# A change to a kernel

A Trainium2 kernel in raw Bass. Each change is traced through the code before it is run; then its result is given, and at the end why.

## The inputs

From the reference program:

~~~python
D_MODEL = 1024
BATCH = 1
SEQ = 256
DEPTH = 2
GRID_W = 64
CTX_LEN = 256
N_MIXERS = 3
CHUNK = 64
EPS = 1e-6
ALPHA = (2 * DEPTH) ** 0.25
BETA = (8 * DEPTH) ** -0.25
M_INNER = 2 * D_MODEL
M_HEADS = 4
M_DV = M_INNER // M_HEADS
M_DQK = M_DV // 2
M_CONV = 3
A_HEADS = 8
A_QLORA = 384
A_KVLORA = 256
A_DNOPE = 128
A_DROPE = 64
A_DV = 128
ROPE_BASE = 10000.0
Q_BLOCK = 128
G_HEADS = 4
G_DK = D_MODEL // (2 * G_HEADS)
G_DV = D_MODEL // G_HEADS
G_RANK = 16
G_TAU = 16.0
FFN_DIM = 2816
FFN_CONV = 3
D_MIX = D_MODEL
N_MIXERS_2 = 4
GROUP_W = D_MIX // N_MIXERS_2
N_PARTS = 10
D_IN = N_PARTS * GROUP_W
CONV_A_K = 31
DIFF_HEADS = 4
DIFF_DQK = GROUP_W // (2 * DIFF_HEADS)
DIFF_DV = 2 * DIFF_DQK
ROPE_HALF = DIFF_DQK // 2
CHUNK_2 = 128
SG_GROUPS = 4
SG_DIM = GROUP_W // SG_GROUPS
CONV_D_K = 3
D_FF = 4 * D_MODEL
_drawn_inputs = setup_inputs
def setup_inputs(seed=0):
    out = dict(first_inputs(seed))
    for name, value in second_inputs(seed + 1).items():
        if name != "x":
            out[name + "_2"] = value
    return out
def setup_inputs(seed=0):
    import zlib
    import numpy as np
    out = dict(_drawn_inputs(seed))
    spreads = {}
    factors = {'ada_b': 3.916,
     'ffn_conv_b': 8.0,
     'm_conv_b': 6.625,
     'm_norm_g': 8.0,
     'a_w_dq': 8.0,
     'a_q_norm': 8.0,
     'a_w_uq': 8.0,
     'a_w_dkv': 4.399,
     'a_kv_norm': 8.0,
     'a_w_ukv': 3.143,
     'a_w_out': 4.073,
     'conv_a_b_2': 8.0,
     'ln_a_g_2': 7.239,
     'ln_a_b_2': 64.0,
     'lam_q1_2': 3.938,
     'lam_k1_2': 5.672,
     'lam_q2_2': 8.0,
     'lam_k2_2': 8.0,
     'subln_g_2': 7.194,
     'sg_ln_g_2': 7.737,
     'sg_ln_b_2': 64.0,
     'sg_b_2': 7.562,
     'norm2_g_2': 3.477}
    for name, (base, spread) in spreads.items():
        noise = np.random.default_rng([zlib.crc32(name.encode()), seed]).standard_normal(out[name].shape)
        drawn = base * np.exp(spread * noise) if base else spread * noise
        out[name] = jnp.asarray(drawn.astype(out[name].dtype))
    for name, factor in factors.items():
        out[name] = (out[name] * factor).astype(out[name].dtype)
    return out
~~~

## The kernel

This version passes the check below. Parts that the changes do not touch are left out, as marked.

~~~python
import math
from contextlib import ExitStack
import numpy as np
import concourse.bass as bass
from concourse import mybir
F32 = mybir.dt.float32
F32R = mybir.dt.float32r
ALU = mybir.AluOpType
ACT = mybir.ActivationFunctionType
AX_X = mybir.AxisListType.X
P = 128
D = 1024
DT = D // P
CTX = 256
T = 512
LAT = slice(CTX, T)
EPS = 1e-6
ALPHA = 4 ** 0.25
NH = 4
FFN_T = 22
# ... lines 21 to 23 left out
UNIT = 1024
# ... lines 25 to 30 left out
DIFF_SCALE = 32 ** -0.5
ADA_PACE = {"og": (1, 1), "up": (0, 1), "v": (1, 1), "qk": (1, 1), "mo": (1, 1), "f1": (0, 1), "z0": (0, 1), "z1": (0, 1),
# ... lines 33 to 51 left out
def plan():
# ... lines 53 to 106 left out
    for u, (ph, g, c, _, _) in enumerate(units):
        count, every = ADA_PACE.get(ph.name, ADA_PACE.get(ph.name[:2], (1, 2)))
        if u < RING or (u - ph.u0) % every or (todo and todo[0] >= 2 * ADA_LAYER and u < mout + 6):
            continue
        for _ in range(min(count, len(todo))):
# ... lines 112 to 121 left out
def dotted_before(name):
    return sum(u < LIN[name].u0 for u, _ in ADA_MACS)
BLOCK_MACS = sum(f < 2 * ADA_LAYER for _, f in ADA_MACS)
# ... lines 125 to 130 stand in the diff
        out[name] = at
        at += n
    return out, at
# ... lines 134 to 142 left out
def score_span(b):
    return (0, slice(b * CTX, (b + 1) * CTX)) if b < 2 else (b - 1, slice(0, T))
# ... lines 145 to 147 left out
def two_stacks(nc, A):
    with ExitStack() as ctx:
        def sb(name, shape, dt=F32, stack=ctx):
            return stack.enter_context(nc.sbuf_tensor(name, shape, dt))
        sems = {}
        def sem(name):
            if name not in sems:
                sems[name] = ctx.enter_context(nc.semaphore(name))
            return sems[name]
# ... lines 157 to 159 left out
        ada_ring = sb("ada_ring", [P, ADA_RING, D])
        ada_junk = sb("ada_junk", [P, D])
        crow = sb("crow", [P, 2, D])
        mod_dot = sb("mod_dot", [P, 2, 48, 2])
        ones = sb("ones", [P, P])
        ident = sb("ident", [P, P])
        vec1 = sb("vec1", [P, NV1])
# ... lines 167 to 172 stand in the diff
        xv = sb("xv", [P, 16 * T])
        X = xv[:, 0:8 * T].rearrange("p (t n) -> p t n", n=T)
        TMP = xv[:, 8 * T:16 * T].rearrange("p (t n) -> p t n", n=T)
        V = xv[:, :].rearrange("p (s e) -> p s e", e=4 * T)
        MEAN, RSTD = TMP[:, 6], TMP[:, 7]
# ... lines 178 to 215 left out
        with ExitStack() as st:
# ... lines 217 to 222 left out
            with ExitStack() as inner:
# ... lines 224 to 233 left out
                vm = sb("vm", [P, 4, D], F32, inner)
# ... lines 235 to 248 left out
        PS = ctx.enter_context(nc.psum_tensor("PS", [P, 8, T], F32))
# ... lines 250 to 257 left out
        def _(sp):
# ... lines 259 to 262 left out
            for i in (4, 0, 5, 1, 6, 2, 7, 3):
                dst = (xv[:] if i < 4 else qk[:].rearrange("p t n -> p (t n)"))[:, (i % 4) * 2 * UNIT:(i % 4 + 1) * 2 * UNIT]
                sp.dma_start(dst, A["ada0"][i]).then_inc(sem(f"ada0_in{i}"), 16)
# ... lines 266 to 282 left out
        def _(pool):
# ... lines 284 to 320 left out
            pool.dma_start(crow[:].rearrange("p v k -> p (v k)"), A["crow"][1:2, :].broadcast_to([P, 2 * D])).then_inc(sem("crow_in1"), 16)
# ... lines 322 to 330 left out
            for l in range(2):
                pool.wait_ge(sem("tile_done"), LIN[f"kv{l}"].t0)
                for name, dst, src in (("drope", drope, A["drope"]), ("drot", drot, A["drot"]), ("sgw", sgw, A["sgw"][l])):
                    pool.dma_start(dst[:], src).then_inc(sem("mix_in"), 16)
# ... lines 335 to 338 left out
            pool.dma_start(A["out"], X[:, :, LAT]).then_inc(sem("out_done"), 16)
        @block.tensor
        def _(pe):
# ... lines 342 to 397 left out
            def sum_squares(n, bank, cols, lhs, width):
                for i in range(n):
                    if i == 0:
                        if ncall[0] > 0:
                            pe.wait_ge(sem("var"), ncall[0])
# ... lines 403 to 405 left out
                    pe.matmul(PS[:, bank, cols], lhs, SQ(nsq[0] - 1)[:, 0:width], start=(i == 0), stop=(i == n - 1))\
                        .then_inc(sem("sq_used"), 1)
            def residual_product(name, hi, lo, full, mean, **more):
                r = rng(full)
                linear(name, hi, lo, **more)
                if mean:
                    nacc[0] += 7
                    pe.wait_ge(sem("tiles_added"), nacc[0])
                    pe.matmul(PS[:, 4, r], ones[:], MEAN[:, r], start=True, stop=True).then_inc(sem("xsum"), 1)
                    sum_squares(8, 5, r, ones[:], T if full else CTX)
                else:
                    pe.wait_ge(sem("var"), ncall[0])
                    ncall[0] += 1
                    nsq[0] += 8
                    pe.wait_ge(sem("sq_used"), nsq[0])
                    pe.matmul(PS[:, 5, r], ones[:], RSTD[:, r], start=True, stop=True).then_inc(sem("xsum"), 1)
# ... lines 422 to 478 left out
            def head_scores(h):
# ... lines 480 to 482 left out
                for b in range(4):
                    if h:
                        pe.wait_ge(sem("pv_used"), 4 * h - 4 + (1, 1, 2, 3)[b])
                    bank, cols = score_span(b)
# ... lines 487 to 490 left out
            def turn_weights(h):
                for b in range(4):
# ... lines 493 to 497 left out
                    for s in range(2 if b < 2 else 4):
                        bank, at = ((4, 5, 3, 3)[s], b * P if s < 2 else (s - 2) * CTX + (b - 2) * P)
# ... lines 500 to 595 left out
            for l in range(2):
# ... lines 597 to 603 left out
                def sum_two(first, what):
# ... lines 605 to 607 left out
                    mm.then_inc(sem("xsum"), 1)
# ... lines 609 to 650 left out
                pe.wait_ge(sem("var"), ncall[0])
# ... lines 652 to 662 left out
                def values(h):
# ... lines 664 to 666 left out
                    for c, nks in ([(slice(0, CTX), 2)] if full else []) + [(LAT, 4)]:
# ... lines 668 to 691 left out
        def _(act):
            nsplit, nsq, nsd, chain = [0], [0], [0], [0]
# ... lines 694 to 709 left out
                split_to(LIN[name].u0 + len(LIN[name].groups) * LIN[name].nch + LEAD)
            def square(ap, width):
                if nsq[0] >= 2:
# ... lines 713 to 723 stand in the diff
            for q in range(4):
                ins = act.activation(crow[:, q // 2, (q % 2) * T:(q % 2 + 1) * T], PS[:, q, :], ACT.Silu)
            ins.then_inc(sem("crow"), 1)
# ... lines 727 to 764 left out
            def q_or_k(i, t):
# ... lines 766 to 768 left out
                act.activation(qk[:, i, :], PS[:, t % BANKS, :], ACT.Copy, scale=1.0 if i < 8 else 1.0 / 16)\
                    .then_inc(sem("free_act"), 1)
                if i == 5:
                    act.wait_ge(sem("gate_neg"), 1)
                    act.activation(gates[:, 4:6, :], gates[:, 4:6, :], ACT.Exp).then_inc(sem("gate_exp"), 1)
                    act.wait_ge(sem("gate_exp"), 1)
                    act.activation(gates[:, 4:6, :], gates[:, 4:6, :], ACT.Ln, bias=1.0).then_inc(sem("gate_ln"), 1)
# ... lines 776 to 779 left out
                if i == 13:
                    act.wait_ge(sem("gcol_t"), 1)
                    act.activation(wgt[:, 3872:3904], PS[:, 4, 32:64], ACT.Exp, scale=-1.0).then_inc(sem("floor"), 1)
# ... lines 783 to 791 left out
            def decays(h):
                for i in range(8):
# ... lines 794 to 801 left out
                    act.activation(WD[:, d, lo + first:hi], PS[:, 4 + d, first:hi - lo], ACT.Exp, bias=mneg[:, d, b, h:h + 1])\
                        .then_inc(sem("expw"), 1)
            def head_squares(h):
# ... lines 805 to 810 left out
                act.activation(hrs, hrs, ACT.Sqrt).then_inc(sem("hsd"), 1)
            def head_norm(h):
                act.wait_ge(sem("hrs"), h + 1)
                for b in range(4):
                    act.activation(gated(h, b), gated(h, b), ACT.Identity, scale=hrs[:, b:b + 1]).then_inc(sem("hs_norm"), 1)
            def head_hi(h, banks):
                for e in range(4):
# ... lines 818 to 820 left out
                    act.activation(hs_hi(i), PS[:, banks[e], :], ACT.Identity, scale=vec1[:, g:g + 1]).then_inc(sem("hs_hi"), 1)
            og = LIN["og"]
            for h in range(NH):
# ... lines 824 to 831 left out
                for b in range(4):
                    lo, hi = w_span(b)
                    act.activation(WD[:, 0, lo:hi], WD[:, 0, lo:hi], ACT.Identity, scale=inv[:, 0, b:b + 1]).then_inc(sem("wscale"), 1)
# ... lines 835 to 848 left out
            only_split("mout")
            def ln_squares(full, n):
                r = rng(full)
# ... lines 852 to 858 stand in the diff
                for t in range(8):
                    act.wait_ge(sem("xn"), 8 * n + t + 1)
                    act.activation(X[:, t, r], X[:, t, r], ACT.Identity, bias=vec1[:, V1["ln_b"] + col + t:V1["ln_b"] + col + t + 1])\
                        .then_inc(sem("xb"), 1)
                    if n_h is not None and t:
                        hi_tile(n_h, t - 1, full)
                if n_h is not None:
                    hi_tile(n_h, 7, full)
            def hi_tile(n, t, full):
                r = rng(full)
                act.wait_ge(sem("h_made"), 8 * n + t + 1)
                act.activation(h_hi[:, t, r], TMP[:, t % 4, r], ACT.Copy).then_inc(sem("h_hi"), 1)
            def conv_ffn(tag, full):
                r = rng(full)
                for half in range(2):
                    ph = LIN[f"{tag}in{half}"]
                    split_to(ph.u0 + ph.nch + LEAD)
                    for f in range(11):
                        act.wait_ge(sem("free_dve"), ph.free0 + 2 * f + 1)
                        act.activation(TMP[:, 2 + f % 2, r], TMP[:, f % 2, r], ACT.Silu).then_inc(sem("sg"), 1)
                        split_to(ph.u0 + (f + 2) * ph.nch + LEAD)
                        act.wait_ge(sem("free_dve"), ph.free0 + 2 * f + 2)
                        act.activation(hid_hi[:, f, r], TMP[:, 4 + f % 2, r], ACT.Copy).then_inc(sem("hid_hi"), 1)
                    only_split(f"{tag}out{half}")
            def mlp(tag, full):
                r = rng(full)
                for half in range(2):
                    ph = LIN[f"{tag}in{half}"]
                    base = hid0[tag] + 16 * half
                    def hi(i):
                        act.wait_ge(sem("prod"), base - 44 + i + 1)
                        act.activation(hid_hi[:, i, r], TMP[:, 4 + i % 2, r], ACT.Copy).then_inc(sem("hid_hi"), 1)
                    def relu(i, t):
# ... lines 892 to 894 left out
                        act.activation(TMP[:, i % 2, r], PS[:, t % BANKS, r], ACT.Relu).then_inc(sem("free_act"), 1)
# ... lines 896 to 914 left out
                square(ckv[:, t, :], T)
            def c_hi(i):
                act.wait_ge(sem("c_made"), i + 1)
# ... lines 918 to 924 stand in the diff
            for t in range(3):
# ... lines 926 to 932 stand in the diff
            phase("uqn", copy_to(lambda i: qn[:, i, :], False))
            phase("uqr", copy_to(lambda i: qr[:, i, :], False))
            def att_copy(i):
# ... lines 936 to 938 left out
                dst = TMP[:, 2:4, :].rearrange("p a (b q) -> p (a b) q", q=CTX)[:, :, (i % 2) * P:(i % 2 + 1) * P]
                act.activation(dst, PS[:, 4 + i % 2, :].rearrange("p (s q) -> p s q", s=4), ACT.Copy)\
                    .then_inc(sem("att_pt"), 1)
            def o_hi(h):
                act.wait_ge(sem("att_o"), h + 1)
                act.activation(h_hi[:, h, LAT], PS[:, 2 + h % 2, 0:CTX], ACT.Copy).then_inc(sem("o_hi"), 1)
            only_split("uqr")
            for i in range(16):
                act.wait_ge(sem("att_nb"), i + 1)
                c = 8 * (i % 2)
                act.activation(TMP[:, i % 2, :], PS[:, i % 2, :], ACT.Exp, bias=small[:, 8 + c:9 + c], scale=MLA_SCALE,
                               accum_out=small[:, 9 + c:10 + c]).then_inc(sem("att_e"), 1)
# ... lines 951 to 960 left out
            def squares_behind(name, full):
                ph, r = LIN[name], rng(full)
                for g in range(5):
                    split_to(ph.u0 + min(g + 1, 4) * ph.nch + LEAD)
                    for t in (2 * g - 2, 2 * g - 1) if g else ():
                        act.wait_ge(sem("free_dve"), ph.free0 + t + 1)
# ... lines 967 to 973 stand in the diff
                        ins = act.activation(h_hi[:, t, c], TMP[:, t % 4, c], ACT.Identity,
                                             bias=mod[:, par, 8 * chunk + t, v:v + 1])
                    ins.then_inc(sem("h_hi"), 1)
            ny, item = [0], [16]
            for l in range(2):
# ... lines 979 to 989 left out
                def z_tile(i, t):
# ... lines 991 to 1002 left out
                            square(z[:, 12 + j, r], n)
                    if i == 10:
# ... lines 1005 to 1011 stand in the diff
                            b = V2["sg_ln_b_2"] + 2 * l + j
                            act.activation(z[:, 12 + j, r], z[:, 12 + j, r], ACT.Identity, bias=vec2[:, b:b + 1])\
# ... lines 1014 to 1030 left out
                def y_hi(j):
                    ny[0] += 1
                    act.wait_ge(sem("y_made"), ny[0] - 2 * l - (0 if j in (4, 5) else 2))
                    act.activation(h_hi[:, j, r], TMP[:, (ny[0] - 1) % 4, r], ACT.Copy).then_inc(sem("y_hi"), 1)
                for j in range(2):
                    act.wait_ge(sem("n2_xc"), 4 * l + 2 + j + 1)
# ... lines 1037 to 1043 stand in the diff
                    if ny[0] > 3:
                        act.wait_ge(sem("y_lo"), ny[0] - 3)
                    act.activation(TMP[:, ny[0] % 4, r], conv[:, j, r], ACT.Silu, bias=vec2[:, b:b + 1],
                                   scale=vec2[:, g:g + 1]).then_inc(sem("conv_y"), 1)
                    act.wait_ge(sem("conv_y"), 2 * l + j + 1)
                    ny[0] += 1
                    act.activation(h_hi[:, j, r], TMP[:, (ny[0] - 1) % 4, r], ACT.Copy).then_inc(sem("y_hi"), 1)
# ... lines 1051 to 1062 left out
                for i, (h, s) in enumerate(items):
# ... lines 1064 to 1066 left out
                    for j in range(2):
                        ins = act.activation(probs[:, i % 2, j, 0:nk], PS[:, 2 * (i % 2) + j, 0:nk], ACT.Exp,
                                             bias=small[:, c + j:c + j + 1], scale=DIFF_SCALE,
                                             accum_out=small[:, c + 2 + j:c + 3 + j])
# ... lines 1071 to 1075 left out
                            y_hi(6 + k - 3)
                probs_copy(len(items) - 1)
                item[0] += len(items)
# ... lines 1079 to 1095 stand in the diff
                    s, w = w_slot(u), A["units_width"][u]
                    dve.wait_ge(sem("w_hi"), u + 1)
                    dve.tensor_tensor(w_lo[:, s, 0:w], raw[:, s, 0:w], w_hi[:, s, 0:w].bitcast(F32), ALU.subtract)\
# ... lines 1099 to 1115 left out
            def chained():
                chain[0] += 1
                return chain[0]
            def phase(name, evacuate):
                ph = LIN[name]
                for g in range(len(ph.groups)):
                    split_to(ph.u0 + (g + 1) * ph.nch + LEAD)
                    for m in range(ph.tpg):
# ... lines 1124 to 1140 stand in the diff
                dve.tensor_scalar(MEAN[:, cols], PS[:, 4, cols], 1.0 / count, None, ALU.mult).then_inc(sem("dve_chain"), 1)
                dve.wait_ge(sem("dve_chain"), chained())
            def modulation(layer, lo, hi, nv=2, gains=()):
# ... lines 1144 to 1153 left out
                bias = vec[:, at + lo:at + hi].rearrange("p (m v) -> p m v", v=1).broadcast_to([P, hi - lo, nv])
                dve.tensor_tensor(mod[:, par, lo:hi, 0:nv], sums, bias, ALU.add).then_inc(sem("mod_read"), 1)
                nmod[0] += 1
                dve.wait_ge(sem("mod_read"), nmod[0])
                for chunk in (1, 4):
                    if lo <= 8 * chunk < hi:
                        scale = mod[:, par, 8 * chunk:8 * chunk + 8, 0:nv]
                        dve.tensor_scalar(scale, scale, 1.0, None, ALU.add).then_inc(sem("dve_chain"), 1)
                        dve.wait_ge(sem("dve_chain"), chained())
                        if gains:
                            g = gains[chunk // 3]
                            gain = vec2[:, g:g + 8].rearrange("p (m v) -> p m v", v=1).broadcast_to([P, 8, nv])
                            dve.tensor_tensor(scale, scale, gain, ALU.mult).then_inc(sem("dve_chain"), 1)
                            dve.wait_ge(sem("dve_chain"), chained())
# ... lines 1168 to 1188 left out
            for t in range(8):
                if t % 4 == 0:
                    dve.wait_ge(sem(f"x0_in{t // 4}"), 16)
                for c, v in halves(True):
                    ins = dve.tensor_scalar(MT[:, t, c], MT[:, t, c], scalar(0, 1, t, v), scalar(0, 0, t, v), ALU.mult, ALU.add)
# ... lines 1194 to 1202 left out
            def conv3(dst, src, taps, bias=None, last=None):
                d, s = segments(dst), segments(src)
                if bias is not None:
                    dve.tensor_scalar(dst, src, taps[1], bias, ALU.mult, ALU.add).then_inc(sem("dve_chain"), 1)
                    dve.wait_ge(sem("dve_chain"), chained())
                else:
                    dve.tensor_scalar(dst, src, taps[1], None, ALU.mult).then_inc(sem("dve_chain"), 1)
                    dve.wait_ge(sem("dve_chain"), chained())
                dve.scalar_tensor_tensor(out=d[:, :, 1:], in0=s[:, :, 0:CTX - 1], scalar=taps[0], in1=d[:, :, 1:],
                                         op0=ALU.mult, op1=ALU.add).then_inc(sem("dve_chain"), 1)
                dve.wait_ge(sem("dve_chain"), chained())
# ... lines 1214 to 1217 left out
                else:
                    ins.then_inc(sem("dve_chain"), 1)
                    dve.wait_ge(sem("dve_chain"), chained())
# ... lines 1221 to 1247 left out
            def forget_gates():
# ... lines 1249 to 1253 left out
                dve.tensor_scalar(gates[:, 4:6, :], gates[:, 2:4, :], -1.0, None, ALU.mult).then_inc(sem("dve_chain"), 1)
                dve.wait_ge(sem("dve_chain"), chained())
                dve.tensor_tensor(gates[:, 4:6, :], gates[:, 4:6, :], gates[:, 2:4, :], ALU.min).then_inc(sem("gate_neg"), 1)
            def gate_sums():
                dve.wait_ge(sem("gate_ln"), 1)
                dve.tensor_scalar(gates[:, 2:4, :], gates[:, 2:4, :], 0.0, None, ALU.min).then_inc(sem("dve_chain"), 1)
                dve.wait_ge(sem("dve_chain"), chained())
                dve.tensor_tensor(gates[:, 2:4, :], gates[:, 2:4, :], gates[:, 4:6, :], ALU.subtract)\
                    .then_inc(sem("dve_chain"), 1)
                dve.wait_ge(sem("dve_chain"), chained())
                def scan(dst, src, op, backward):
                    d, s = gates[:, dst, :], gates[:, src, :]
                    if not backward:
                        dve.tensor_tensor_scan(d, s, s, 0.0, op, ALU.bypass).then_inc(sem("dve_chain"), 1)
                        dve.wait_ge(sem("dve_chain"), chained())
                        return
                    dve.tensor_tensor_scan(d[:, 0:CTX][:, ::-1], s[:, 0:CTX][:, ::-1], s[:, 0:CTX][:, ::-1], 0.0, op, ALU.bypass)\
                        .then_inc(sem("dve_chain"), 1)
                    dve.wait_ge(sem("dve_chain"), chained())
                    dve.tensor_tensor_scan(d[:, LAT][:, ::-1], s[:, LAT][:, ::-1], s[:, LAT][:, ::-1], d[:, 0:1], op, ALU.bypass)\
                        .then_inc(sem("dve_chain"), 1)
                    dve.wait_ge(sem("dve_chain"), chained())
# ... lines 1276 to 1281 left out
                dve.tensor_tensor(gates[:, 4:6, :], gates[:, 4:6, :], gates[:, 2:4, :], ALU.add).then_inc(sem("gate_m"), 1)
# ... lines 1283 to 1300 left out
            def head_weights(h):
                for i in range(8):
# ... lines 1303 to 1305 left out
                    bank, cols = score_span(b)
# ... lines 1307 to 1314 left out
                    .then_inc(sem("dve_chain"), 1)
                dve.wait_ge(sem("dve_chain"), chained())
                dve.tensor_tensor(den, den, floor[:, :, :, h], ALU.max).then_inc(sem("dve_chain"), 1)
                dve.wait_ge(sem("dve_chain"), chained())
                dve.reciprocal(inv, den).then_inc(sem("inv"), 1)
                dve.wait_ge(sem("inv"), h + 1)
                for b in range(4):
# ... lines 1322 to 1324 left out
                    dve.scalar_tensor_tensor(out=WD[:, 0, lo + first:hi], in0=WD[:, 1, lo + first:hi], scalar=inv[:, 1, b:b + 1],
                                             in1=WD[:, 0, lo + first:hi], op0=ALU.mult, op1=ALU.add).then_inc(sem("wsum"), 1)
            def head_gated(h):
# ... lines 1328 to 1332 left out
                dve.tensor_scalar(hrs, hsq, 1.0 / T, EPS, ALU.mult, ALU.add).then_inc(sem("hvar"), 1)
                dve.wait_ge(sem("hsd"), h + 1)
                dve.reciprocal(hrs, hrs).then_inc(sem("hrs"), 1)
# ... lines 1336 to 1347 left out
            dve.tensor_scalar(X[:, :, :], X[:, :, :], ALPHA, None, ALU.mult).then_inc(sem("dve_chain"), 1)
            dve.wait_ge(sem("dve_chain"), chained())
            nacc = [0]
            def residual(name, full, par, chunk, adds=None):
                r = rng(full)
                sq0 = nsq_after[nvar[0]] - 8
                def add_tile(i):
# ... lines 1355 to 1357 left out
                    first = X[:, 0, r] if i == 1 else MEAN[:, r]
                    dve.tensor_tensor(MEAN[:, r], first, X[:, i, r], ALU.add).then_inc(sem("tiles_added"), 1)
                    nacc[0] += 1
                def add_square(i):
                    dve.wait_ge(sem("sq_made"), sq0 + i + 1)
                    if i > 1:
                        dve.wait_ge(sem("sq_used"), sq0 + i)
                    n = r.stop - r.start
                    first = SQ(sq0)[:, 0:n] if i == 1 else RSTD[:, r]
                    dve.tensor_tensor(RSTD[:, r], first, SQ(sq0 + i)[:, 0:n], ALU.add)\
                        .then_inc(sem("sq_used"), 2 if i == 1 else 1)
                def evacuate(i, t):
# ... lines 1370 to 1372 left out
                    for c, v in halves(full):
                        ins = dve.scalar_tensor_tensor(out=X[:, i, c], in0=PS[:, t % BANKS, c], scalar=scalar(par, chunk, i, v),
                                                       in1=X[:, i, c], op0=ALU.mult, op1=ALU.add)
# ... lines 1376 to 1385 left out
            def h_lo_tile(n, t, full):
                r = rng(full)
                dve.wait_ge(sem("h_hi"), 8 * n + t + 1)
                dve.tensor_tensor(h_lo[:, t, r], TMP[:, t % 4, r], h_hi[:, t, r].bitcast(F32), ALU.subtract)\
                    .then_inc(sem("h_lo"), 1)
            def layer_norm(n, full, gcol_at, n_h):
                r = rng(full)
# ... lines 1393 to 1399 stand in the diff
                    if n_h is not None and t > 1:
                        h_lo_tile(n_h, t - 2, full)
                if n_h is not None:
                    h_lo_tile(n_h, 6, full)
                    h_lo_tile(n_h, 7, full)
            def conv_ffn(tag, layer, full):
                r = rng(full)
                dve.wait_ge(sem("h_made"), 16 if full else 32)
                dve.tensor_scalar(X[:, :, r], X[:, :, r], ALPHA, None, ALU.mult).then_inc(sem("dve_chain"), 1)
                dve.wait_ge(sem("dve_chain"), chained())
                for half in range(2):
                    ph = LIN[f"{tag}in{half}"]
                    base = hid0[tag] + 11 * half
                    def lo(f):
                        dve.wait_ge(sem("hid_hi"), base + f + 1)
                        dve.tensor_tensor(hid_lo[:, f, r], TMP[:, 4 + f % 2, r], hid_hi[:, f, r].bitcast(F32), ALU.subtract)\
                            .then_inc(sem("hid_lo"), 1)
                    split_to(ph.u0 + ph.nch + LEAD)
                    for f in range(11):
# ... lines 1419 to 1421 left out
                        bias = col(vec1, V1["ffn_conv_b"] + layer * FFN_T + tile)
# ... lines 1423 to 1425 left out
                        conv3(TMP[:, f % 2, r], PS[:, t % BANKS, r], taps, bias, last="free_dve")
# ... lines 1427 to 1433 left out
                        dve.tensor_tensor(TMP[:, 4 + f % 2, r], TMP[:, 2 + f % 2, r], PS[:, (t + 1) % BANKS, r], ALU.mult)\
# ... lines 1435 to 1440 left out
            modulation(1, 16, 48, 1)
            layer_norm(1, True, 8, 2)
            dve.tensor_scalar(X[:, :, LAT], X[:, :, LAT], ALPHA, None, ALU.mult).then_inc(sem("dve_chain"), 1)
# ... lines 1444 to 1450 stand in the diff
                j = i if i < 2 else i - 2
                dve.tensor_tensor(dst[:, j, :], src[:, j, :], hi[:, j, :].bitcast(F32), ALU.subtract).then_inc(sem("c_lo"), 1)
            for t in range(2):
                dve.scalar_tensor_tensor(out=ckv[:, t, :], in0=ckv[:, t, :], scalar=col(vec1, V1["a_kv_norm"] + t),
                                         in1=RSTD, op0=ALU.mult, op1=ALU.mult).then_inc(sem("c_made"), 1)
            c_lo(0)
# ... lines 1457 to 1463 stand in the diff
            for i in (2, 3, 4):
                c_lo(i)
            for name in ("ukv", "uqn", "uqr"):
                only_split(name)
            def rotate(i, n, n0, ap, table, bank):
                dve.wait_ge(sem("rot"), n0 + min(i // 2 * 2 + 2, n))
                tmp = TMP[:, i, 0:CTX]
                dve.tensor_tensor(tmp, PS[:, bank + i // 2, (i % 2) * CTX:(i % 2 + 1) * CTX], table[:, 1, :], ALU.mult)
                dve.tensor_tensor(ap, ap, table[:, 0, :], ALU.mult).then_inc(sem("dve_chain"), 1)
                dve.wait_ge(sem("dve_chain"), chained())
                dve.tensor_tensor(ap, ap, tmp, ALU.add).then_inc(sem("roped"), 1)
            for i in range(5):
                rotate(i, 5, 0, kr[:, LAT] if i == 4 else qr[:, i, :], arope, 4)
            dve.wait_ge(sem("roped"), 5)
            def mla_probs(i):
                c = 8 * (i % 2)
                dve.wait_ge(sem("att_e"), i + 1)
                dve.reciprocal(small[:, 11 + c:12 + c], small[:, 9 + c:10 + c]).then_inc(sem("dve_chain"), 1)
                dve.wait_ge(sem("dve_chain"), chained())
                dve.tensor_scalar(scale_of(i, 0), ident[:], small[:, 11 + c:12 + c], None, ALU.mult)\
                    .then_inc(sem("att_p"), 1)
            def o_lo(h):
                dve.wait_ge(sem("o_hi"), h + 1)
                dve.tensor_tensor(h_lo[:, h, LAT], PS[:, 2 + h % 2, 0:CTX], h_hi[:, h, LAT].bitcast(F32), ALU.subtract)\
                    .then_inc(sem("o_lo"), 1)
            for i in range(16):
                c = 8 * (i % 2)
                dve.wait_ge(sem("att_s"), i + 1)
                dve.tensor_reduce(small[:, 10 + c:11 + c], PS[:, i % 2, :], AX_X, ALU.max).then_inc(sem("dve_chain"), 1)
                dve.wait_ge(sem("dve_chain"), chained())
                dve.tensor_scalar(small[:, 8 + c:9 + c], small[:, 10 + c:11 + c], -MLA_SCALE, None, ALU.mult)\
# ... lines 1495 to 1502 left out
            dve.wait_ge(sem("vec2_in"), 16)
            modulation(2, 0, 48, gains=(V2["norm1_g_2"], V2["norm2_g_2"]))
# ... lines 1505 to 1511 stand in the diff
                        ins = dve.scalar_tensor_tensor(out=h_lo[:, t, c], in0=TMP[:, t % 4, c], scalar=scalar(par, chunk, t, v),
                                                       in1=h_hi[:, t, c].bitcast(F32), op0=ALU.add, op1=ALU.subtract)
                    ins.then_inc(sem("h_lo"), 1)
                for t in range(8):
                    if t >= 4:
                        dve.wait_ge(sem("h_lo"), 8 * n_h + t - 3)
                    for c, v in halves(full):
                        ins = dve.scalar_tensor_tensor(out=TMP[:, t % 4, c], in0=X[:, t, c], scalar=scalar(par, chunk + 1, t, v),
                                                       in1=RSTD[:, c], op0=ALU.mult, op1=ALU.mult)
# ... lines 1521 to 1524 left out
            def mlp(tag, full, par):
                r = rng(full)
                for half in range(2):
                    name = f"{tag}in{half}"
                    base = hid0[tag] + 16 * half
                    def lo(i):
                        dve.wait_ge(sem("hid_hi"), base + i + 1)
                        dve.tensor_tensor(hid_lo[:, i, r], TMP[:, 4 + i % 2, r], hid_hi[:, i, r].bitcast(F32), ALU.subtract)\
                            .then_inc(sem("hid_lo"), 1)
                    def square_relu(i, t):
                        dve.wait_ge(sem("free_act"), LIN[name].free0 + i + 1)
                        dve.wait_ge(sem("hid_lo"), base + i - 1)
                        dve.tensor_tensor(TMP[:, 4 + i % 2, r], TMP[:, i % 2, r], TMP[:, i % 2, r], ALU.mult)\
# ... lines 1538 to 1544 left out
            for l in range(2):
# ... lines 1546 to 1556 left out
                seqs = slice(0, 2) if full else slice(1, 2)
                def gated_linear_unit():
                    dve.memset(glu[:].rearrange("p j s n -> p (j s n)"), 0.0).then_inc(sem("dve_chain"), 1)
                    dve.wait_ge(sem("dve_chain"), chained())
# ... lines 1561 to 1564 left out
                    ins.then_inc(sem("dve_chain"), 1)
                    dve.wait_ge(sem("dve_chain"), chained())
                def tap(k, j):
                    dst, src = segments(conv[:, j, r]), glu[:, j, seqs, k:k + CTX]
                    w = col(vec2, V2["conv_a_w_2"] + (31 * l + k) * 2 + j)
                    if k == 0:
                        ins = dve.tensor_scalar(dst, src, w, col(vec2, V2["conv_a_b_2"] + 2 * l + j), ALU.mult, ALU.add)
                    else:
                        dve.wait_ge(sem("tap"), 60 * l + 2 * k + j - 1)
                        ins = dve.scalar_tensor_tensor(out=dst, in0=src, scalar=w, in1=dst, op0=ALU.mult, op1=ALU.add)
# ... lines 1575 to 1577 left out
                for g in range(len(zp.groups)):
                    split_to(zp.u0 + (g + 1) * zp.nch + LEAD)
                    if g == 2:
                        gated_linear_unit()
                        a = 56 + 4 * l
                        dve.tensor_tensor(small[0:32, 48:50], small[0:32, a:a + 2], small[0:32, a + 2:a + 4], ALU.mult)\
                            .then_inc(sem("lam_prod"), 1)
                    if g == 4:
                        mean(CTX, r)
                        for j in range(2):
                            dve.tensor_tensor(z[:, 12 + j, r], z[:, 12 + j, r], MEAN[:, r], ALU.subtract)\
                                .then_inc(sem("n2_xc"), 1)
                    if g == 5:
                        dve.wait_ge(sem("lam_exp"), l + 1)
                        dve.tensor_tensor(small[:, 52:53], small[:, 51:52], small[:, 50:51], ALU.subtract)\
                            .then_inc(sem("dve_chain"), 1)
                        dve.wait_ge(sem("dve_chain"), chained())
                        dve.tensor_scalar(small[:, 53:54], small[:, 52:53], -lam_init, None, ALU.add).then_inc(sem("lam"), 1)
                        dve.tensor_scalar(small[:, 54:55], col(vec2, V2["subln_g_2"] + l), 1.0 - lam_init, None, ALU.mult)\
# ... lines 1597 to 1603 stand in the diff
                                                     op0=ALU.mult, op1=ALU.mult).then_inc(sem("sv_n"), 1)
                    if g >= 2:
                        for k, j in taps[:CONV_TAPS]:
# ... lines 1607 to 1611 left out
                for i in range(4):
                    rotate(i, 4, 5 + 4 * l, z[:, 4 + i, LAT], drope, 0)
                mean(CTX, r)
                for j in range(2):
                    dve.tensor_tensor(conv[:, j, r], conv[:, j, r], MEAN[:, r], ALU.subtract).then_inc(sem("n2_xc"), 1)
                def y_slot():
                    if ny[0] - 3 > 0:
                        dve.wait_ge(sem("y_lo"), ny[0] - 3)
                    ny[0] += 1
                    return TMP[:, (ny[0] - 1) % 4, r]
                def y_lo(j, at):
                    dve.wait_ge(sem("y_hi"), at)
                    dve.tensor_tensor(h_lo[:, j, r], TMP[:, (at - 1) % 4, r], h_hi[:, j, r].bitcast(F32), ALU.subtract)\
                        .then_inc(sem("y_lo"), 1)
                dve.wait_ge(sem("roped"), 5 + 4 * (l + 1))
                for j in range(2):
                    dve.wait_ge(sem("sg_mm"), 2 * l + j + 1)
                    dve.wait_ge(sem("gelu_u"), 2 * l + j + 1)
                    out = y_slot()
                    bias = sgb[:, j, :].rearrange("p (c q) -> p c q", c=1).broadcast_to([P, n // P, P])
                    dve.tensor_tensor(out.rearrange("p (c q) -> p c q", q=P), PS[:, 5 + j, r].rearrange("p (c q) -> p c q", q=P),
# ... lines 1633 to 1639 stand in the diff
                    y_lo(4 + j, 8 * l + 1 + j)
                    ny[0] += 1
                def short_conv(j):
                    out = y_slot()
                    dve.tensor_tensor(z[:, 16 + j, r], z[:, 16 + j, r], z[:, 18 + j, r], ALU.mult)\
                        .then_inc(sem("dve_chain"), 1)
                    dve.wait_ge(sem("dve_chain"), chained())
                    conv3(out, z[:, 16 + j, r], [col(vec2, V2["conv_d_w_2"] + (3 * l + k) * 2 + j) for k in range(3)])
                    dve.tensor_tensor(out, out, z[:, 14 + j, r], ALU.mult).then_inc(sem("y_made"), 1)
# ... lines 1649 to 1657 left out
                def probabilities(i):
# ... lines 1659 to 1661 left out
                    dve.reciprocal(small[:, c + 6:c + 8], small[:, c + 2:c + 4]).then_inc(sem("dve_chain"), 1)
                    dve.wait_ge(sem("dve_chain"), chained())
                    dve.tensor_tensor(small[:, c + 7:c + 8], small[:, c + 7:c + 8], small[:, 53:54], ALU.mult)\
                        .then_inc(sem("dve_chain"), 1)
                    dve.wait_ge(sem("dve_chain"), chained())
                    dve.tensor_scalar(scale_of(i, 0), ident[:], small[:, c + 6:c + 7], None, ALU.mult)
                    dve.tensor_scalar(scale_of(i, 1), ident[:], small[:, c + 7:c + 8], None, ALU.mult)\
                        .then_inc(sem("att_p"), 1)
                def out_tile(j):
                    dve.wait_ge(sem("att_o"), 8 + 4 * l + 2 * j + 2)
                    dve.tensor_copy(TMP[:, j, r], PS[:, 6, r]).then_inc(sem("ot"), 1)
                for i, (h, s) in enumerate(items):
                    nk, c = (CTX if s < 2 else T), 8 + 8 * (i % 2)
                    dve.wait_ge(sem("att_s"), base + i + 1)
                    for j in range(2):
                        ins = dve.tensor_reduce(small[:, c + 4 + j:c + 5 + j], PS[:, 2 * (i % 2) + j, 0:nk], AX_X, ALU.max)
                    ins.then_inc(sem("dve_chain"), 1)
                    dve.wait_ge(sem("dve_chain"), chained())
                    dve.tensor_scalar(small[:, c:c + 2], small[:, c + 4:c + 6], -DIFF_SCALE, None, ALU.mult).then_inc(sem("att_nb"), 1)
# ... lines 1681 to 1683 left out
                    if h == 2 and i == 2 * len(toks) + 1:
                        dve.wait_ge(sem("y_lo"), 8 * l + 6)
                        out_tile(0)
# ... lines 1687 to 1693 stand in the diff
                    dve.wait_ge(sem("y_made"), 6 * l + 5 + j)
                for j in range(2):
                    y_lo(2 + j, 8 * l + 7 + j)
# ... lines 1697 to 1703 stand in the diff
def tiles_of(a):
    return np.ascontiguousarray(a.T.reshape(-1, P, a.shape[0]).transpose(1, 0, 2))
def columns_of(arrays, spec):
# ... lines 1707 to 1724 left out
def kernel(**inputs):
# ... lines 1726 to 1737 left out
    ada = np.concatenate([a[n][l].T.reshape(ADA_LAYER, P, D) for n in ("ada_w", "ada_w_2") for l in range(2)])
    shift, scale = a["ada_w"][0][:, :D], a["ada_w"][0][:, D:2 * D]
    ada0 = np.concatenate([part.reshape(4, 2, P, UNIT).transpose(0, 2, 1, 3).reshape(4, P, 2 * UNIT)
                           for part in (shift, scale.T)])
# ... lines 1742 to 1746 left out
    arrays = {
        "weights": weights,
        "ada": np.ascontiguousarray(ada[ADA0:]),
        "crow": np.ascontiguousarray(np.stack([np.concatenate([a["c" + s].reshape(D), a["c_ctx" + s].reshape(D)])
# ... lines 1751 to 1782 left out
~~~

## The check

Each version is built for the chip and then run in the instruction-level simulator with its race detector on. The run must end, and the outputs must be finite and agree with the reference within bounds. A version can fail by a data race, a semaphore race, a deadlock, NaN or inf, wrong values, a read of memory that it has not written, or a refusal by the build. The simulator fills memory that was never written with NaN and refuses most reads of bytes that still belong to an earlier tile.

## Change 1, to the kernel above

~~~diff
--- before.py
+++ after.py
@@ -125,6 +125,7 @@
 assert dotted_before("mout") + ADA0 >= ADA_LAYER and dotted_before("dkv") + ADA0 >= 2 * ADA_LAYER
 assert dotted_before("kv0") + ADA0 >= 3 * ADA_LAYER and dotted_before("kv1") == len(ADA_MACS)
 nsq_after = list(np.cumsum([8, 8, 2, 3, 8, 8] + [8, 2, 2, 1, 1, 8] * 2 + [8]).tolist())
+RMS_SUMS = {5: 7, 6: 8, 7: 11, 8: 12}
 def columns(spec):
     at, out = 0, {}
     for name, n in spec:
@@ -167,6 +168,7 @@
         cond = sb("cond", [P, 2, 8, 2])
         mod = sb("mod", [P, 2, 48, 2])
         small = sb("small", [P, 64])
+        eps = sb("eps", [P, 1])
         with ExitStack() as st:
             h0_hi = sb("h0_hi", [P, 8, T], F32R, st)
             h0_lo = sb("h0_lo", [P, 8, T], F32R, st)
@@ -713,11 +715,17 @@
                     act.wait_ge(sem("sq_used"), nsq[0] - 1)
                 act.activation(SQ(nsq[0])[:, 0:width], ap, ACT.Square).then_inc(sem("sq_made"), 1)
                 nsq[0] += 1
-            def root(ap):
+            def root(ap, bank, cols, count, xsum=None):
+                if xsum:
+                    act.wait_ge(sem("xsum"), xsum)
+                else:
+                    act.wait_ge(sem("sq_used"), nsq_after[nsd[0]])
                 nsd[0] += 1
+                act.activation(ap, PS[:, bank, cols], ACT.Ln, scale=1.0 / count, bias=eps[:]).then_inc(sem("var"), 1)
                 act.wait_ge(sem("var"), nsd[0])
-                act.activation(ap, ap, ACT.Sqrt).then_inc(sem("sd"), 1)
+                act.activation(ap, ap, ACT.Exp, scale=-0.5).then_inc(sem("rstd"), 1)
             act.wait_ge(sem("consts_in"), 96)
+            act.wait_ge(sem("eps"), 1)
             act.activation(cond[:].rearrange("p a b c -> p (a b c)"), cond[:].rearrange("p a b c -> p (a b c)"),
                            ACT.Silu).then_inc(sem("cond"), 1)
             act.wait_ge(sem("crow_mm"), 1)
@@ -852,7 +860,7 @@
                 for t in range(8):
                     act.wait_ge(sem("xc"), 8 * n + t + 1)
                     square(X[:, t, r], T if full else CTX)
-                root(RSTD[:, r])
+                root(RSTD[:, r], 5, r, D)
             def layer_norm(n, full, col, n_h):
                 ln_squares(full, n)
                 r = rng(full)
@@ -918,7 +926,7 @@
                 dst, src = (ckv_hi[:, i, :], ckv[:, i, :]) if i < 2 else (cq_hi[:, i - 2, :], cq[:, i - 2, :])
                 act.activation(dst, src, ACT.Copy).then_inc(sem("c_hi"), 1)
             phase("dkr", copy_to(lambda i: kr[:, :]))
-            root(RSTD)
+            root(RSTD, 5, slice(0, T), CTX)
             c_hi(0)
             c_hi(1)
             phase("dq", copy_to(lambda i: cq[:, i, :], False))
@@ -926,7 +934,7 @@
                 act.wait_ge(sem("free_act"), LIN["dq"].free0 + t + 1)
                 square(cq[:, t, :], CTX)
             phase("ukn", copy_to(lambda i: kn[:, i, :]))
-            root(MEAN[:, 0:CTX])
+            root(MEAN[:, 0:CTX], 5, slice(0, CTX), 3 * P)
             for i in (2, 3, 4):
                 c_hi(i)
             phase("ukv", copy_to(lambda i: vm[:, i % 4, (i // 4) * T:(i // 4 + 1) * T]))
@@ -967,7 +975,7 @@
                         square(X[:, t, r], T if full else CTX)
             def rms(n_h, full, chunk, par):
                 r = rng(full)
-                root(RSTD[:, r])
+                root(RSTD[:, r], 5, r, D, RMS_SUMS.get(n_h))
                 for t in range(8):
                     act.wait_ge(sem("h_made"), 8 * n_h + t + 1)
                     for i, (c, v) in enumerate(halves(full)):
@@ -1005,7 +1013,7 @@
                         act.wait_ge(sem("lam_mm"), l + 1)
                         act.activation(small[:, 50:52], PS[:, 6, 0:2], ACT.Exp).then_inc(sem("lam_exp"), 1)
                     if i == 12:
-                        root(RSTD[:, r])
+                        root(RSTD[:, r], 5, r, CTX)
                     if i == 13:
                         for j in range(2):
                             act.wait_ge(sem("sv_n"), 2 * l + j + 1)
@@ -1037,7 +1045,7 @@
                     square(conv[:, j, r], n)
                 for j in (4, 5):
                     y_hi(j)
-                root(RSTD[:, r])
+                root(RSTD[:, r], 5, r, CTX)
                 for j in range(2):
                     act.wait_ge(sem("conv_n"), 2 * l + j + 1)
                     g, b = V2["ln_a_g_2"] + 2 * l + j, V2["ln_a_b_2"] + 2 * l + j
@@ -1079,17 +1087,18 @@
                 for j in range(2):
                     act.wait_ge(sem("ot"), 2 * l + j + 1)
                     square(TMP[:, j, r], n)
-                    root(RSTD[:, r])
+                    root(RSTD[:, r], 5, r, 64)
                 for j in (2, 3):
                     y_hi(j)
                 squares_behind(f"wo{l}", full)
                 rms(5 + 2 * l, full, 3, l)
                 mlp(f"g{l}", full)
-            root(RSTD[:, LAT])
+            root(RSTD[:, LAT], 5, LAT, D, RMS_SUMS[8])
         @block.vector
         def _(dve):
             nstep = [0]
             nsplit, nvar, chain, nmean, ny, natt, nmod = [0], [0], [0], [0], [0], [0], [0]
+            dve.memset(eps[:], EPS).then_inc(sem("eps"), 1)
             def split_to(n):
                 while nsplit[0] < min(n, len(UNITS)):
                     u = nsplit[0]
@@ -1124,17 +1133,10 @@
                         evacuate(g * ph.tpg + m, ph.t0 + g * ph.tpg + m)
             def only_split(name):
                 split_to(LIN[name].u0 + len(LIN[name].groups) * LIN[name].nch + LEAD)
-            def rstd(bank, count, cols, dst, added=False):
+            def rstd(added=False):
                 nvar[0] += 1
-                if added:
-                    nmean[0] += 1
-                    dve.wait_ge(sem("xsum"), nmean[0])
-                else:
-                    dve.wait_ge(sem("sq_used"), nsq_after[nvar[0] - 1])
-                dve.tensor_scalar(dst, PS[:, bank, cols], 1.0 / count, EPS, ALU.mult, ALU.add).then_inc(sem("var"), 1)
-                dve.wait_ge(sem("sd"), nvar[0])
-                dve.reciprocal(dst, dst).then_inc(sem("dve_chain"), 1)
-                dve.wait_ge(sem("dve_chain"), chained())
+                nmean[0] += added
+                dve.wait_ge(sem("rstd"), nvar[0])
             def mean(count, cols):
                 nmean[0] += 1
                 dve.wait_ge(sem("xsum"), nmean[0])
@@ -1393,7 +1395,7 @@
                 mean(D, r)
                 for t in range(8):
                     dve.tensor_tensor(X[:, t, r], X[:, t, r], MEAN[:, r], ALU.subtract).then_inc(sem("xc"), 1)
-                rstd(5, D, r, RSTD[:, r])
+                rstd()
                 for t in range(8):
                     dve.scalar_tensor_tensor(out=X[:, t, r], in0=X[:, t, r], scalar=col(vec1, V1["ln_g"] + gcol_at + t),
                                              in1=RSTD[:, r], op0=ALU.mult, op1=ALU.mult).then_inc(sem("xn"), 1)
@@ -1444,7 +1446,7 @@
             dve.wait_ge(sem("dve_chain"), chained())
             only_split("dkv")
             only_split("dkr")
-            rstd(5, CTX, slice(0, T), RSTD)
+            rstd()
             def c_lo(i):
                 dve.wait_ge(sem("c_hi"), i + 1)
                 dst, src, hi = (ckv_lo, ckv, ckv_hi) if i < 2 else (cq_lo, cq, cq_hi)
@@ -1457,7 +1459,7 @@
             c_lo(1)
             only_split("dq")
             only_split("ukn")
-            rstd(5, 3 * P, slice(0, CTX), MEAN[:, 0:CTX])
+            rstd()
             for t in range(3):
                 dve.scalar_tensor_tensor(out=cq[:, t, :], in0=cq[:, t, :], scalar=col(vec1, V1["a_q_norm"] + t),
                                          in1=MEAN[:, 0:CTX], op0=ALU.mult, op1=ALU.mult).then_inc(sem("c_made"), 1)
@@ -1505,7 +1507,7 @@
             layer_norm(3, False, 24, None)
             def rms(n_h, full, par, chunk):
                 r = rng(full)
-                rstd(5, D, r, RSTD[:, r], added=n_h > 4)
+                rstd(n_h > 4)
                 def lo(t):
                     dve.wait_ge(sem("h_hi"), 8 * n_h + t + 1)
                     for c, v in halves(full):
@@ -1597,7 +1599,7 @@
                             .then_inc(sem("dve_chain"), 1)
                         dve.wait_ge(sem("dve_chain"), chained())
                     if g == 6:
-                        rstd(5, CTX, r, RSTD[:, r])
+                        rstd()
                         for j in range(2):
                             gain = col(vec2, V2["sg_ln_g_2"] + 2 * l + j)
                             dve.scalar_tensor_tensor(out=z[:, 12 + j, r], in0=z[:, 12 + j, r], scalar=gain, in1=RSTD[:, r],
@@ -1633,7 +1635,7 @@
                                       bias, ALU.add).then_inc(sem("sg_used"), 1)
                     dve.wait_ge(sem("sg_used"), 2 * l + j + 1)
                     dve.tensor_tensor(out, out, z[:, 10 + j, r], ALU.mult).then_inc(sem("y_made"), 1)
-                rstd(5, CTX, r, RSTD[:, r])
+                rstd()
                 for j in range(2):
                     dve.tensor_tensor(conv[:, j, r], conv[:, j, r], RSTD[:, r], ALU.mult).then_inc(sem("conv_n"), 1)
                 for j in range(2):
@@ -1687,7 +1689,7 @@
                 out_tile(1)
                 natt[0] += len(items)
                 for j in range(2):
-                    rstd(5, 64, r, RSTD[:, r])
+                    rstd()
                     out = y_slot()
                     dve.scalar_tensor_tensor(out=out, in0=TMP[:, j, r], scalar=small[:, 54:55], in1=RSTD[:, r],
                                              op0=ALU.mult, op1=ALU.mult).then_inc(sem("y_made"), 1)
@@ -1697,7 +1699,7 @@
                 residual(f"wo{l}", full, l, 2, "squares")
                 rms(5 + 2 * l, full, l, 3)
                 mlp(f"g{l}", full, l)
-            rstd(5, D, LAT, RSTD[:, LAT], added=True)
+            rstd(True)
             for t in range(8):
                 dve.scalar_tensor_tensor(out=X[:, t, LAT], in0=X[:, t, LAT], scalar=col(vec2, V2["final_g_2"] + t),
                                          in1=RSTD[:, LAT], op0=ALU.mult, op1=ALU.mult).then_inc(sem("final"), 1)
~~~

### Trace

1. Hunks in order.
- `RMS_SUMS = {5: 7, 6: 8, 7: 11, 8: 12}`: constants for `xsum`.
- `eps`: a new [P, 1] F32 SBUF tensor.
- ACT `root`: waits for `xsum` or `sq_used`, does Ln from PSUM into `ap` (increments `var`), then Exp in place (increments `rstd`). A wait on `eps` is added.
- ACT callers: layer norm, dkv, dq (into `MEAN`), `rms`, z tile 12, conv, the two `ot` roots, and the last norm. All read bank 5.
- DVE: memset of `eps`. `rstd()` loses its PSUM read, its `var` increment, the reciprocal and the `sd` wait, and now waits for `rstd`.
- DVE callers: the same nine places.

2. Is `eps` written before use? `dve.memset(eps[:], EPS).then_inc(sem("eps"), 1)` comes first in the vector block, and ACT has `act.wait_ge(sem("eps"), 1)` before any root. The tensor comes from the outer stack, so no other buffer takes its bytes later. It costs 4 bytes per partition before any padding; no total can be formed. A [P, 1] bias operand is a form ACTIVATE takes, and ACT may read PSUM. Closed.

3. Is the arithmetic the same? The old result was 1/sqrt(sum/count + EPS). The new one is exp(-0.5·ln(sum/count + EPS)). The counts passed are D, CTX, 3 * P, D, CTX, CTX, 64 and D, each equal to its removed counterpart. The Trainium skill's "ScalarE: Activation LUTs" page gives exp an error of up to 165 ULP, about 2e-5 relative. That is small, and nothing here suggests it passes a bound.

4. Are the `sq_used` thresholds right? The old DVE code raised `nvar` and read `nsq_after[nvar[0] - 1]`; ACT reads `nsq_after[nsd[0]]` before raising `nsd`. First root: index 0, value 8. Third (dkv): index 2, value 18. Fourth (dq): 21. Last: index 18, which takes the `xsum` branch. The list has 6 + 12 + 1 = 19 entries for 19 roots. DVE still raises `nvar`, which `residual` uses in `nsq_after[nvar[0]] - 8`. Equal.

5. Are the `xsum` numbers right? Four layer norms take 1 to 4. `rms` with n_h = 4 has no added sum. Layer 0: the mean at g == 4 is 5, the conv mean is 6, and `rms` 5 is 7. The next residual gives 8 for n_h = 6. Layer 1: means 9 and 10, `rms` 7 is 11, and the last is 12. These match `RMS_SUMS`, and `nmean[0] += added` keeps the DVE count in step.

6. Can moving `var` to ACT make a cycle? PE waits for `var` before it refills bank 5. Root 0 of the `ot` pair needs one square and one matmul, and the next square is issued by ACT after it, so PE's next wait is met. For dkv, ACT reaches the root after `dkr` and before `phase("dq", ...)`, whose squares feed the next sum. The `else` branch of `residual_product` waits for an earlier root, already passed by ACT. The removed `sd` wait goes with its increment. No cycle appears in the printed lines; the PE body for the second block is largely left out.

7. Could ACT read bank 5 while DVE is in it? DVE reads `PS[:, 5 + j, r]` for the gate and then raises `sg_used`. The old order had DVE read the gate from bank 5 before the conv sum from the same bank, so PE had to put the conv sum there after the gate read. ACT waits for that sum. The PE lines themselves are left out; no fault is visible.

8. Who still reads the destination when ACT overwrites it? DVE used to make this write itself, behind its own waits, so each root needs a new check.
- Layer norm n: RSTD was last read by `xn` of norm n - 1. ACT has waited for the current `xc`, which DVE issues later. Ordered.
- dkv: ACT waited for all eight `xn` of norm 1. Ordered.
- dq into MEAN: the last reads are the `xc` subtractions, also waited for.
- `rms` 4: the `xn` waits of norm 3 cover it.
- z tile 12: RSTD was read by the `h_made` instructions, and ACT's `rms` loop waits up to `8 * n_h + 8`.
- conv: RSTD was read by the `sv_n` pair, and ACT waits for both at i == 13.
- `rms` 5 to 8: RSTD holds DVE's partial sum, read by PE's `ones` matmul, which raises the very `xsum` that ACT waits for.

9. The `ot` pair, layer 0, j = 0. RSTD was read by the `conv_n` multiplies, and ACT waited for both. ACT does `square(TMP[:, 0, r])`, waits for `sq_used`, and does Ln and Exp into RSTD, giving `rstd` its tenth increment. DVE's `rstd()` passes, then `y_slot()` may wait for `y_lo`, then it issues `scalar_tensor_tensor(out=out, in0=TMP[:, j, r], scalar=small[:, 54:55], in1=RSTD[:, r], ...)` with increment `y_made`.

10. The `ot` pair, j = 1. ACT's next instructions are `act.wait_ge(sem("ot"), 2 * l + j + 1)`, the square of `TMP[:, 1, r]`, and root 10, whose Ln writes the same `RSTD[:, r]`. Does any of these waits include DVE's read of step 9? `ot` reaching 2 comes from `out_tile(1)`, which DVE issues before its j loop. `sq_used` comes from PE's matmul, which needs `sq_made` (ACT) and `var` (now ACT too). The first `y_made` wait on ACT is in `y_hi(2)`, after both roots. DVE's `y_made` wait holds only DVE.

11. Could PE bring in the missing order? `sum_squares` shows only the `var` wait; three of its lines are left out, as is the second-block PE code around these sums. Before the change, DVE wrote RSTD itself, after its own wait on `y_made`, so PE needed no wait on `y_made` here. After it, `var` no longer carries DVE's progress at all. In the printed code ACT may write RSTD for j = 1 while DVE reads it for j = 0, or before DVE starts, which would scale output tile 0 by tile 1's norm.

12. Weighing. Counts, thresholds, operands and the other eight root sites hold. The fault is the write-after-read on RSTD = TMP[:, 7] between ACT's second `ot` root and DVE's first product. It repeats in layer 1. The missing order exists on every schedule as far as the shown lines tell; wrong values would depend on timing. A race detector is expected to report a data race first.

Verdict before the run: it fails with a data race (chance of passing: 7 in 100).

### Result

The version failed with a data race.

~~~text
RaceCondition: Single-core race (core 0)
WRITE(xv) without proper synchronization with prior op READ(xv) which is DVE instruction #1567, but this WRITE is only synchronized with DVE instructions through #1566.
Prior Instruction I-21292 : DVE TensorScalarPtr wait:S[y_lo]>=3 out=[dt.float32@xv_set+5120:[[8192, 128], [1, 512]]] in=[dt.float32@xv_set+4096:[[8192, 128], [1, 512]], dt.float32@small_set+54:[[64, 128], [1, 1]], dt.float32@xv_set+7680:[[8192, 128], [1, 512]]] op0=AluOpType.mult reverse0=False op1=AluOpType.mult reverse1=False apply_transpose=False is_tensor_scalar_addr=False is_scalar_tensor_tensor=True is_tensor_tensor_scan=False negate_second_output=False  update:S[y_made]++1
Current Instruction I-16722 : ACT Activation wait:S[sq_used]>=51 out=[dt.float32@xv_set+7680:[[8192, 128], [1, 512]]] in=[dt.float32@PS_set+2560:[[4096, 128], [1, 512]], dt.float32@eps_set:[[1, 128], [1, 1]], 0.015625, 0] func=ActivationFunctionType.Ln  update:S[var]++1
~~~

## Trying a fix

Step 10 found it: ACT I-16722, the Ln of the second `ot` root (`sq_used` 51), writes `xv` at 7680, `RSTD`, while DVE #1567, the j = 0 product, may still read it. ACT must wait for that product's `y_made`, number 6 * l + 5, before root j = 1.

~~~diff
--- before.py
+++ after.py
@@ -1088,4 +1088,6 @@
                     act.wait_ge(sem("ot"), 2 * l + j + 1)
                     square(TMP[:, j, r], n)
+                    if j:
+                        act.wait_ge(sem("y_made"), 6 * l + 5)
                     root(RSTD[:, r], 5, r, 64)
                 for j in (2, 3):
~~~

DVE raises `y_made` six times a layer; its own wait `6 * l + 5 + j` confirms the first product's number. That product needs only the first root and earlier `y_lo` counts, so the wait makes no cycle. The increment it leaves uncounted follows the second root. Steps 8 and 9 cover the other roots. The remaining risk is in left-out lines: a bank 5 reuse in layer 1, or values past a bound. Chance of passing: 87 in 100.

The patched version passed the check.

The run confirms that the awaited count closes the race and makes no cycle or wrong values in the simulator; the patched version was not run on a chip. The patch cures the fault and gives up the overlap of the second Ln and Exp with the first product. "ACT must wait" is too strong: a second buffer would also do. "Steps 8 and 9 cover the other roots" overlooks step 8's slip on norm 2.

## Why change 1 failed

The rule, stated by the Trainium skill's architecture overview: engines run in parallel, so only a semaphore orders an ACT write after a DVE read.

Before the change DVE wrote RSTD itself in `rstd`, after its own `dve.wait_ge(sem("y_made"), 6 * l + 5 + j)`.

On a chip ACT could overwrite RSTD before or during the first product, scaling tile 0 by tile 1's norm; harm is possible, not run.

The trace in hindsight. The forecast before the run was right. Step 10 decided it, with 9 and 11.

Step 10 is false in "The first `y_made` wait on ACT is in `y_hi(2)`": `y_hi(4)` and `y_hi(5)` wait for `y_made` before the conv root, and the `y_hi(6 + k - 3)` calls wait for it before the `ot` pair. The counts they wait for predate the product, so the finding stands. Step 11 overstates in "`var` no longer carries DVE's progress at all": ACT raises `var` after its own waits on DVE, such as `ot`, so it carries DVE's progress up to those, but not the product.

Step 8 is false in "RSTD was last read by `xn` of norm n - 1" for norm 2: the dkv root lies between, and the `ckv` products read RSTD later. ACT awaits their `c_made` in `c_hi`, so that root is still ordered.

Steps 6, 7 and 11 rested partly on left-out PE lines. The message settles 11's doubt: nothing on that path carries the product. The pass of the patched version settles 6 and 7 for the simulator.

To carry over. When a write to a reused buffer moves from the engine that reads it to another engine, find for each write the wait on the new writer that covers, directly or through other engines, every earlier read of those bytes, including the reads of the previous loop trip.
